# A change to a kernel

A Trainium2 kernel in raw Bass. Each change is traced through the code before it is run; then its result is given, and at the end why.

## The inputs

From the reference program:

~~~python
D_MODEL = 1024
BATCH = 1
SEQ = 256
DEPTH = 2
DA_HEADS = 4
DA_HEAD_DIM = 64
DA_WIDTH = DA_HEADS * 2 * DA_HEAD_DIM
CONV_CH = 512
CONV_WIDTH = 31
SB_HEADS = 8
SB_HEAD_DIM = 64
SB_WIDTH = SB_HEADS * SB_HEAD_DIM
N_BRANCH = 3
Q_BLOCK = 128
ROPE_THETA = 10000.0
MAX_POS_OFFSET = 1024
EPS = 1e-6
NEG_INF = -1e30
IN_SIZES = (DA_WIDTH, DA_WIDTH, DA_WIDTH, 2 * CONV_CH, SB_WIDTH, SB_WIDTH, SB_WIDTH, N_BRANCH * D_MODEL)
IN_COLS = sum(IN_SIZES)
IN_SPLITS = tuple(int(v) for v in np.cumsum(IN_SIZES)[:-1])
N_EXPERTS = 64
TOP_K = 8
N_GROUPS = 8
TOPK_GROUPS = 4
EXPERT_FF = 256
SHARED_FF = 256
ROUTED_SCALE = 2.5
EXPERT_BLOCK = 128
CTX_LEN = 256
GRID_W = 64
N_EVEN = (DEPTH + 1) // 2
N_ODD = DEPTH // 2
M_HEADS = 4
M_HEAD_DIM = D_MODEL // M_HEADS
M_WIDTH = M_HEADS * M_HEAD_DIM
M_CHUNK = 128
M_CONV = 3
P_WINDOWS = (2, 4, 8, 16)
P_GROUPS = len(P_WINDOWS)
P_GROUP_DIM = D_MODEL // P_GROUPS
P_WIDTH = P_GROUPS * P_GROUP_DIM
AB_WIDTH = M_WIDTH + P_WIDTH
def setup_inputs(seed=0):
    out = dict(first_inputs(seed))
    for name, value in second_inputs(seed + 1).items():
        if name != "x":
            out[name + "_2"] = value
    return out
def setup_inputs(seed=0):
    import zlib
    import numpy as np
    out = dict(_drawn_inputs(seed))
    spreads = {}
    factors = {'norm_mix_g': 4.078,
     'qn_g': 5.141,
     'kn_g': 6.735,
     'lam_q1': 4.167,
     'lam_k1': 6.063,
     'subln_g': 4.576,
     'b_dw': 5.315,
     'conv_ln_g': 6.273,
     'conv_ln_b': 8.0,
     'b_proj_b': 5.381,
     'g_pre_2': 3.778,
     'g_post_2': 7.163,
     'ab_mnorm_2': 22.421,
     'ab_pool_scale_2': 8.0,
     'c_sink_2': 64.0,
     'lam_q2': 2.858}
    for name, (base, spread) in spreads.items():
        noise = np.random.default_rng([zlib.crc32(name.encode()), seed]).standard_normal(out[name].shape)
        drawn = base * np.exp(spread * noise) if base else spread * noise
        out[name] = __import__('jax').numpy.asarray(drawn.astype(out[name].dtype))
    for name, factor in factors.items():
        out[name] = (out[name] * factor).astype(out[name].dtype)
    return out
~~~

## The kernel

This version passes the check below. Parts that the changes do not touch are left out, as marked.

~~~python
import math
from contextlib import ExitStack
import numpy as np
import concourse.bass as bass
from concourse import mybir
F32 = mybir.dt.float32
I32 = mybir.dt.int32
U32 = mybir.dt.uint32
ALU = mybir.AluOpType
ACT = mybir.ActivationFunctionType
AX = mybir.AxisListType.X
P = 128
D = 1024
# ... lines 14 to 35 left out
HEADS = (slice(0, 64), slice(64, P))
BOTH = (slice(0, SLOTS), slice(SLOTS, P))
# ... lines 38 to 41 left out
def passes():
    out, at = [], {1: FIXED, 2: FIXED + ALONE, 4: NARROW}
    for p, n in enumerate(ORDER):
# ... lines 45 to 49 left out
        out.append([(first + u, slice(u * w, (u + 1) * w)) for u in range(n)])
# ... lines 51 to 55 left out
def make_consts():
    p = np.arange(P)
    cols = []
    at = [0]
    def add(name, a):
# ... lines 61 to 63 left out
        cols.append(a)
# ... lines 65 to 79 left out
    add("eps", np.full((P, 1), EPS))
# ... lines 81 to 84 left out
    before = np.where(p[:, None] < p[None, :], 0.0, NEG)
# ... lines 86 to 119 left out
    return np.ascontiguousarray(np.concatenate(cols, 1))
class Signal:
    def __init__(self, sem, name, table, ps):
        self.sem, self.name, self.table, self.ps, self.n = sem, name, table, ps, 0
# ... lines 124 to 134 left out
    def all(self):
        return self.sem, self.n
class Kit:
    def __init__(self, nc, ctx, I, consts, out):
        self.nc, self.ctx, self.I, self.consts, self.out = nc, ctx, I, consts, out
        self.te, self.ac, self.ve, self.gp, self.sp = nc.tensor, nc.scalar, nc.vector, nc.gpsimd, nc.sync
        self.ev, self.ps = {}, {}
        self.pe = Signal(self.sem("matmul_done"), "pe", self.ev, self.ps)
        self.act = Signal(self.sem("act_done"), "act", self.ev, self.ps)
        self.dve = Signal(self.sem("dve_done"), "dve", self.ev, self.ps)
        self.pool = Signal(self.sem("pool_done"), "pool", self.ev, self.ps)
# ... lines 146 to 151 left out
        self.s_par, self.s_out = self.sem("params_landed"), self.sem("out_written")
# ... lines 153 to 156 left out
        self.items, self.flat = [], {}
# ... lines 158 to 174 left out
class Program:
    def __init__(self, gen):
        self.gen, self.need, self.over = gen, None, False
    def go(self, K):
        if self.over or (self.need is not None and self.need not in K.ev):
            return False
        try:
            while self.need is None or self.need in K.ev:
                self.need = self.gen.send(None if self.need is None else K.ev[self.need])
# ... lines 184 to 186 left out
def run(K, programs, lasting=()):
# ... lines 188 to 208 left out
def meet(K, eng, own, name, wait=True):
    K.ev[("end", name, own.name)] = own.all()
# ... lines 211 to 220 left out
    def __init__(self, K, at=0):
        self.K, self.at = K, at
# ... lines 223 to 232 left out
def memory(K):
    nc, ctx = K.nc, K.ctx
    late = CONST_COLS["band"][0]
    K.cst = K.sb("cst", [P, late + 2048])
    K.cst_place = K.cst[:, late:late + 2048]
    K.ring_t = K.sb("ring", [P, UNITS * UNIT])
    K.x_halves = K.sb("xT", [P, 2, 8, 256])
    K.xT = K.x_halves[:, 1]
    K.hT = K.sb("hT", [P, 4096])
    K.par = K.sb("par", [P, 938])
    K.by_rank = [K.sb("by_rank", [P, EXPERTS])[:, :].bitcast(I32)] * LAYERS
    K.ar = K.sb("ar", [P, AR_COLS])
    K.banks = [ctx.enter_context(nc.psum_tensor(f"ps{i}", [P, 512], F32)) for i in range(8)]
    K.wdw = [K.sb(f"wdw{l}", [P, 124]) for l in range(LAYERS)]
    K.pmisc = K.sb("pmisc", [P, P])
    K.cosT, K.sinT = K.sb("cosT", [P, 256]), K.sb("sinT", [P, 256])
    K.landed = [K.sem(f"ring_landed{i}") for i in range(2 * UNITS)]
    K.mod_kept = [nc.dram_tensor(f"mod_kept{i}", (8, D), F32).ap() for i in range(4)]
    K.s_more = [[K.sem(f"more_landed{l}{i}") for i in range(2)] for l in range(LAYERS)]
    K.more = [[Signal(K.sem(f"more_{n}{l}"), n, K.ev, K.ps) for n in ("pe", "act", "dve")] for l in range(LAYERS)]
    K.h = K.hT[:, 0:2048].rearrange("p (k t) -> p k t", k=8)
    K.merged = K.hT[:, 2048:4096].rearrange("p (k t) -> p k t", k=8)
    K.ident, K.ones = C(K, "ident"), C(K, "ones")
# ... lines 256 to 261 left out
    K.craw = col(24).rearrange("p (c k) -> p c k", c=3)
    K.cact = col(24).rearrange("p (c k) -> p c k", c=3)
    K.bmod = [col(48).rearrange("p (j k) -> p j k", j=6) for _ in range(LAYERS)]
    K.bmod2 = [col(24).rearrange("p (j k) -> p j k", j=3) for _ in range(2)]
    K.gmix, K.gffn, K.gpre, K.gpost = [[col(8) for _ in range(2)] for _ in range(4)]
    K.brow = [col(64) for _ in range(LAYERS)]
    K.bgate, K.sink = col(4), col(16)
    K.mods = [col(48).rearrange("p (c j k) -> p c j k", c=1, j=6) for _ in range(LAYERS)]
    K.mods2 = [col(48).rearrange("p (c j k) -> p c j k", c=2, j=3) for _ in range(2)]
    K.neglam, K.sublnS = [[col(1) for _ in range(LAYERS)] for _ in range(2)]
    K.lams, K.lexp = col(4), col(4)
    K.amix, K.affn = [[col(8) for _ in range(LAYERS)] for _ in range(2)]
    K.sc2, K.gt2 = [[col(16).rearrange("p (s k) -> p s k", s=2) for _ in range(2)] for _ in range(2)]
    K.e_x, K.t_x = [[col(MORE)] * LAYERS for _ in range(2)]
    K.e_int = [col(1).bitcast(I32) for _ in range(LAYERS)]
    K.n_int = [col(1).bitcast(I32) for _ in range(LAYERS)]
    K.ctx_st = col(4)
def C(K, name):
    o, n = CONST_COLS[name]
    return K.cst[:, o:o + n]
def k_major(flat, n, k=8):
    return flat[:, 0:k * n].rearrange("p (k n) -> p k n", k=k)
# ... lines 284 to 303 left out
def ring_plan(K):
    I = K.I
    def cols(key, w, c0, n, units):
        src = w.rearrange("(p k) n -> p k n", k=8)[:, :, c0:c0 + n]
        K.plan(key, units, [(lambda f: k_major(f, n), src)])
    def gate(l, b):
        for q in range(2):
            cols(("in", l, 4 + b, q), I["w_in"][l], (4 + b) * D + q * 512, 512, 2)
    def half(key, w, q):
        src = w.rearrange("(k p) n -> p k n", k=8)[:, 4 * q:4 * q + 4, :]
        K.plan(key, 2, [(lambda f: k_major(f, D, 4), src)])
# ... lines 315 to 317 left out
    def shared(l):
        K.plan(("up", l, EXPERTS), 2, [(lambda f: f[:, 0:UNIT], I["ws1"][l].rearrange("(p k) f -> p (k f)", k=8)),
                                       (lambda f: f[:, UNIT:2 * UNIT], I["ws3"][l].rearrange("(p k) f -> p (k f)", k=8))])
        K.plan(("down", l, EXPERTS), 1, [(lambda f: k_major(f, D, 2), I["ws2"][l].rearrange("(j p) n -> p j n", j=2))])
# ... lines 322 to 346 left out
    def mod(name, l, j):
        for q in range(2):
            cols((name, l, j, q), I["w_mod" if name == "mod" else "w_mod_2"][l], j * D + q * 512, 512, 2)
    for j in (1, 0):
        mod("mod", 0, j)
    for l in range(LAYERS):
        if l == 1:
            mod(*early_parts(l)[0])
        for n, b in enumerate((1, 2, 0, 3)):
            for q in range(2):
                cols(("in", l, b, q), I["w_in"][l], b * D + q * 512, 512, 2)
# ... lines 358 to 370 left out
        cols(("router", l), I["w_router"][l], 0, EXPERTS, 1)
# ... lines 372 to 374 left out
    cols(("gates",), abw, 7 * D, 16, 1)
    rows(("poolw",), I["ab_pool_w_2"][0].rearrange("g c d -> (g c) d"), 8, 1)
    for g in range(4):
        cols(("pin", g), abw, 5 * D + g * 256, 256, 1)
        cols(("pgate", g), abw, 6 * D + g * 256, 256, 1)
    for h in range(4):
        for n, b in (("q", 0), ("k", 1), ("v", 2), ("o", 3), ("z", 4)):
            cols((n, h), abw, b * D + h * 256, 256, 1)
    for j in (1, 0):
        rows(("about", j), I["ab_w_out_2"][0, j * D:(j + 1) * D, :], 8, 4)
    cw = I["c_w_in_2"][0]
    for j in range(4):
        cols(("cq", j), cw, j * 256, 256, 1)
    cols(("ckv",), cw, D, 512, 2)
    cols(("cz",), cw, D + 512, D, 4)
    rows(("cout",), I["c_w_out_2"][0], 8, 4)
    pos, live, base = 0, [], None
    K.loads = []
    def ring(key, pos, units, parts):
# ... lines 394 to 396 left out
        K.flat[key] = K.ring_t[:, pos * UNIT:(pos + units) * UNIT]
        K.loads.append((key, [("used", *x[2]) for x in under], [(dst(K.flat[key]), src) for dst, src in parts]))
        return pos + units
    for key, units, parts, place in K.items:
        if place is None:
            pos, base = ring(key, pos if pos + units <= UNITS else 0, units, parts), None
        elif not isinstance(place[0], str):
            K.flat[key] = place[0]
# ... lines 405 to 409 left out
            ring(key, 2 * ((base + 4) % 5) + place[1], units, parts)
        else:
            ring(key, UNITS - 1, units, parts)
def expert_weights(K, l, e, name, k):
    w = K.I[name][l][bass.ds(e, 1), :, :]
    return w.rearrange("a (p k) f -> p (a k f)", k=k)
def sp_program(K):
    sp, landed = K.sp, K.landed
    sp.dma_start(K.cst[:, 0:FIRST], K.consts[:, 0:FIRST]).then_inc(K.s_first, 16)
    sp.dma_start(K.xin, K.I["x"][0].rearrange("(i p) d -> p i d", p=P)).then_inc(K.s_x, 16)
    sp.dma_start(K.bmod[0], K.I["b_mod"][0].rearrange("(j p k) -> p j k", j=6, k=8)).then_inc(K.s_part, 16)
    sp.dma_start(K.gmix[0], by_feature(K.I["norm_mix_g"][0])).then_inc(K.s_part, 16)
    counts, expert = [0] * len(landed), {}
    for n, (key, under, parts) in enumerate(K.loads):
        if key[0] == "up" and FIXED <= key[2] < EXPERTS:
            sp.wait_ge(*(yield ("ranked", key[1])))
            expert[key[1:]] = sp.value_load(K.by_rank[key[1]][0:1, key[2]:key[2] + 1], min_val=0, max_val=EXPERTS - 1)
        for event in under:
            sp.wait_ge(*(yield event))
        k = n % len(landed)
        for dst, src in parts:
            if key[0] in ("up", "down") and key[2] < EXPERTS:
                src = expert_weights(K, key[1], expert.get(key[1:], key[2]), *src)
            sp.dma_start(dst, src).then_inc(landed[k], 16)
            counts[k] += 16
# ... lines 435 to 443 stand in the diff
    K.posf, K.ang, K.rn, K.wrap = [arena(256) for _ in range(4)]
    K.rt0 = arena(2, 1024)
    K.xin = K.hT[:, 0:2048].rearrange("p (i d) -> p i d", i=2)
    I = K.I
    K.misc, at = [], 0
    K.misc_rows = []
    def row(key, src):
        nonlocal at
        n = src.shape[0]
        K.misc_rows.append((K.rows[at:at + n, 2, 0:src.shape[1]], src))
        K.misc.append((key, at, n))
        at += n
    row("conv", I["ab_conv_2"][0].rearrange("j (c q) -> (j c) q", q=P))
    for l in range(LAYERS):
        for n in ("b_dw", "conv_ln_g", "conv_ln_b", "b_proj_b"):
            row((n, l), I[n][l].rearrange("(c q) -> c q", q=P))
        row(("subln_g", l), I["subln_g"][l].rearrange("(c q) -> c q", q=P))
    row("mnorm", I["ab_mnorm_2"][0].rearrange("(c q) -> c q", q=P))
    row("pscale", I["ab_pool_scale_2"][0].rearrange("(c q) -> c q", q=P))
    for l in range(LAYERS):
        for n in ("qn_g", "kn_g"):
            src = I[n][l].rearrange("(c q) -> c q", c=1)
            K.misc_rows.append((K.rows[at:at + 1, 2, 64:128], src))
            row((n, l), src)
    K.n_rows = at
    K.PM = {k: K.pmisc[:, o:o + n] for k, o, n in K.misc}
def act_params(K):
    ac, I = K.ac, K.I
# ... lines 472 to 475 left out
def pool_params(K):
    I = K.I
    K.gp.wait_ge(*(yield ("ring", "mod", 0, 1, 1)))
    def load(dst, src, slow=False):
        K.gp.dma_start(dst, src, allow_slow_non_contiguous=slow).then_inc(K.s_par, 16)
# ... lines 481 to 503 left out
    K.ev["params",] = (K.s_par, K.n_par)
# ... lines 505 to 508 left out
def pe_mod_rows(K, name, l, j, col, only=None):
    te = K.te
    for q in range(2):
        w = k_major(K.flat[name, l, j, q], 512)
# ... lines 513 to 559 left out
def pe_mod_later(K, l, n0, n1, bank=None):
    for name, q, j in later_parts(l)[n0:n1]:
        col = first_cond(K) if name == "mod" else (lambda kk: K.cact2[:, kk, :])
        yield from pe_mod_rows(K, name, q, j, col, only=bank)
# ... lines 564 to 567 left out
def pool_mods(K, l, n0, n1):
    gp, parts = K.gp, early_parts(l) + later_parts(l)
    for n in range(n0, min(n1, len(parts))):
# ... lines 571 to 578 left out
        K.ev["mod_kept", *key] = (K.s_kept, K.n_kept)
        gp.wait_ge(*K.ev["mod_kept", *key])
        gp.dma_start(col[:, 0:r, :], kept[0:r, :].rearrange("r (p k) -> p r k", k=8)).then_inc(K.s_col, 16)
        K.ev["mod_col", *key] = (K.s_col, K.n_kept)
def dve_mod_sum(K, dst, src, bias, key):
    ve = K.ve
    ve.tensor_reduce(dst, src, AX, ALU.add).then_inc(*K.dve())
    ve.wait_ge(*K.dve.all())
    ve.tensor_tensor(dst, dst, bias, ALU.add).then_inc(*K.dve(*key))
# ... lines 588 to 627 left out
    ac = K.ac
# ... lines 629 to 658 left out
    ac = K.ac
# ... lines 660 to 667 left out
def dve_tables(K):
    ve, own = K.ve, K.dve.all
# ... lines 670 to 680 left out
    ve.tensor_scalar(ang, K.posf, C(K, "inv"), None, ALU.mult).then_inc(*K.dve())
# ... lines 682 to 712 left out
def act_norm_sum(K, tag, c0, n, sq, r, before, table=True):
    ac = K.ac
# ... lines 715 to 717 left out
    for k in range(0, 8, 2):
        for key in before(k):
            ac.wait_ge(*(yield key))
        ac.activation(sq[:, k:k + 2, :], K.xT[:, k:k + 2, :], ACT.Square).then_inc(*K.act("sq", tag, k))
    ac.wait_ge(*(yield ("norm_sum", tag)))
    ac.activation(r, K.ps["norm_sum", tag][:, 0:n], ACT.Ln, bias=C(K, "eps"), scale=1.0 / D).then_inc(*K.act())
    ac.wait_ge(*K.act.all())
    ac.activation(r, r, ACT.Exp, scale=-0.5).then_inc(*K.act("rstd", tag))
def act_norm_shift(K, tag, n, h, shift):
    for k in range(8):
        for s in range(n // 256):
            seg = slice(s * 256, (s + 1) * 256)
            K.ac.wait_ge(*(yield ("normed", tag, k, s)))
            K.ac.activation(h[:, k, seg], h[:, k, seg], ACT.Identity,
                            bias=shift[s][:, k:k + 1]).then_inc(*K.act("h", tag, k, s))
def act_norm(K, tag, c0, n, h, shift, sq, r, before, table=True):
# ... lines 734 to 742 left out
def dve_norm(K, tag, c0, n, h, scale, r):
    ve = K.ve
    assert (c0, n) == (256, 256)
    ve.wait_ge(*(yield ("rstd", tag)))
    for k in range(8):
        for s in range(n // 256):
            seg = slice(s * 256, (s + 1) * 256)
            ve.scalar_tensor_tensor(h[:, k, seg], K.xT[:, k, :], scale[s][:, k:k + 1],
                                    r[:, seg], ALU.mult, ALU.mult).then_inc(*K.dve("normed", tag, k, s))
def dve_scale(K, dst, part, gain):
    K.ve.scalar_tensor_tensor(dst, part, 1.0, gain, ALU.add, ALU.mult).then_inc(*K.dve())
def layer_memory(K):
    arena = Arena(K)
    K.sq8, K.r1 = arena(8, 256), arena(256)
    arena = Arena(K)
    K.qR, K.kR = arena(4, 256), arena(4, 256)
    K.va, K.vc = arena(2, 512), arena(2, 512)
    K.hpad, K.acc = arena(4, 286), arena(4, 256)
    K.qc, K.kc = K.merged[:, 0:4, :], K.merged[:, 4:8, :]
    keep = arena.at
    K.q_raw, K.q_sq, K.q_t1, K.q_r = [[arena(2, 256) for _ in range(2)] for _ in range(4)]
    arena = Arena(K, keep)
    K.oa, K.oc = arena(4, 256), arena(4, 256)
    K.diff = [dict(s=arena(2, 256), a=arena(256), st=arena(8), at=arena(3, P), o=arena(256)) for _ in range(2)]
    K.stick_z, K.stick_e = [[arena(384) for _ in range(2)] for _ in range(2)]
    K.lnm, K.lnr = arena(256), arena(256)
    K.rt1 = [arena(1024) for _ in range(2)]
    K.mcol = [arena(8, 8) for _ in range(6)]
    room = arena(256)
    K.mcol += [room[:, n * 64:(n + 1) * 64].rearrange("p (a b) -> p a b", a=8) for n in range(4)]
    K.cact2 = room.rearrange("p (a b) -> p a b", a=8)
    K.gate_a = K.x_halves[:, 0]
    K.ob = K.hpad[:, :, 0:256]
    arena = Arena(K)
    K.f_y, K.sg = [arena(256) for _ in range(3)], arena(8, 256)
def mix_ready(K, l):
    return (lambda k: ()) if l == 0 else (lambda k: (("res", l - 1, k), ("res", l - 1, k + 1)))
def in_halves(K, l, b):
    return [k_major(K.flat["in", l, b, q], 512) for q in range(2)]
# ... lines 782 to 848 left out
def pe_turning(K, l, it):
# ... lines 850 to 852 left out
    te.matmul(bs[:, :], C(K, "blk64"), K.q_sq[it % 2], start=True, stop=True).then_inc(*K.pe("q_ss", l, it, ps=bs))
    bw = yield from K.bank(("q_sin", l, it))
    te.matmul(bw[:, :], C(K, "swap_half"), K.q_raw[it % 2], start=True, stop=True).then_inc(*K.pe("q_sw", l, it, ps=bw))
def act_projections(K, l):
    ac = K.ac
# ... lines 858 to 884 left out
    for it in range(4):
        gain = K.PM["qn_g" if it < 2 else "kn_g", l]
        ac.wait_ge(*(yield ("q_ps", l, it)))
        ps = K.ps["q_ps", l, it][:, :].rearrange("p (c t) -> p c t", c=2)
# ... lines 889 to 893 left out
        ac.activation(K.q_raw[it % 2], ps, ACT.Copy, scale=gain).then_inc(*K.act("q_raw", l, it))
        ac.activation(K.q_sq[it % 2], ps, ACT.Square).then_inc(*K.act("q_sq", l, it))
# ... lines 896 to 907 left out
def dve_conv(K, l, n0, n1):
    ve = K.ve
    for n in range(n0, n1):
# ... lines 911 to 915 left out
        else:
            ve.wait_ge(*K.ev["conv", l, n - 4])
# ... lines 918 to 921 left out
    ve, own = K.ve, K.dve.all
# ... lines 923 to 965 left out
    gp = K.gp
# ... lines 967 to 976 left out
def pe_diff(K, l, heads, banks):
    te, M, n = K.te, K.diff[heads[0]], 0
    for hd in heads:
        for i in range(2):
            w = (i + 1) * P
            for mp in range(2):
                b = yield from K.bank(("d_s", l, hd, i, mp), only=banks[n % 2])
                n += 1
                rows = slice(mp * 64, mp * 64 + 64)
# ... lines 986 to 1007 left out
def act_diff(K, l, heads):
    ac, M = K.ac, K.diff[heads[0]]
    s, st, at = M["s"], M["st"], M["at"]
    for hd in heads:
        for i in range(2):
# ... lines 1013 to 1015 left out
            for mp in range(2):
                ac.activation(s[:, mp, 0:w], s[:, mp, 0:w], ACT.Exp, bias=st[:, 2 + mp:3 + mp],
                              accum_out=st[:, 4 + mp:5 + mp]).then_inc(*K.act("d_exp", l, hd, i, mp))
# ... lines 1019 to 1025 left out
        ac.activation(M["o"], K.ps["d_pv", l, hd][:, 0:256], ACT.Square).then_inc(*K.act("d_sq", l, hd))
# ... lines 1027 to 1030 left out
        ac.activation(M["a"], K.ps["d_ss", l, hd][:, 0:256], ACT.Ln, bias=C(K, "eps"),
                      scale=1.0 / P).then_inc(*K.act())
        ac.wait_ge(*K.act.all())
        ac.activation(M["a"], M["a"], ACT.Exp, scale=-0.5).then_inc(*K.act("d_rstd", l, hd))
        yield PAUSE
def dve_diff(K, l, heads):
    ve, own, M = K.ve, K.dve.all, K.diff[heads[0]]
    s, st, a = M["s"], M["st"], M["a"]
    mask = C(K, "causal")
# ... lines 1040 to 1069 left out
def pe_stick(K, l, own_bank, banks):
    te, z, e = K.te, K.stick_z, K.stick_e
    for c in range(4):
        for u in range(2):
# ... lines 1074 to 1076 left out
            rows = slice(u * 64, u * 64 + 64)
# ... lines 1078 to 1082 left out
        for u in range(2):
            b = yield from K.bank(("s_log", l, c, u), only=banks[u])
            te.wait_ge(*(yield ("s_l", l, c, u)))
            te.matmul(b[:, 256:384], C(K, "from_s"), e[u][:, 256:384], start=True, stop=True)
            te.matmul(b[:, 0:P], C(K, "from_s"), e[u][:, 0:P], start=True, stop=True)
            products(te, b[:, P:256], [(C(K, "from_s"), e[u][:, P:256]),
# ... lines 1089 to 1099 left out
def act_stick(K, l):
    ac, z, e = K.ac, K.stick_z, K.stick_e
    for c in range(4):
# ... lines 1103 to 1108 left out
        for u in range(2):
            ac.wait_ge(*K.ev["s_abs", l, c, u])
            ac.activation(e[u], e[u], ACT.Exp, scale=-1.0).then_inc(*K.act("s_exp", l, c, u))
        for u in range(2):
            ac.wait_ge(*K.ev["s_exp", l, c, u])
            ac.activation(e[u], e[u], ACT.Ln, bias=K.ones[:, 0:1]).then_inc(*K.act("s_ln", l, c, u))
# ... lines 1115 to 1121 left out
def dve_stick(K, l):
    ve, z, e = K.ve, K.stick_z, K.stick_e
    for c in range(4):
        yield PAUSE
        for u in range(2):
# ... lines 1127 to 1129 left out
            ve.scalar_tensor_tensor(z[u], K.ps["s_qk", l, c, u][:, 0:384], 0.125, C(K, "before"), ALU.mult,
# ... lines 1131 to 1151 left out
def act_conv(K, l):
    ac = K.ac
    yield from pause(9)
    ac.wait_ge(*(yield ("c_sum", l)))
    ac.activation(K.lnm, K.ps["c_sum", l][:, 0:256], ACT.Copy, scale=1.0 / 512).then_inc(*K.act("c_mean", l))
    yield from pause(2)
    ac.wait_ge(*(yield ("c_centred", l)))
    ac.activation(K.ob, K.acc, ACT.Square).then_inc(*K.act("c_sq", l))
    yield from pause(2)
    ac.wait_ge(*(yield ("c_ss", l)))
    ac.activation(K.lnr, K.ps["c_ss", l][:, 0:256], ACT.Ln, bias=C(K, "eps"), scale=1.0 / 512).then_inc(*K.act())
    ac.wait_ge(*K.act.all())
    ac.activation(K.lnr, K.lnr, ACT.Exp, scale=-0.5).then_inc(*K.act("c_rstd", l))
def dve_conv_end(K, l):
    ve = K.ve
# ... lines 1167 to 1227 left out
def pe_merge(K, l):
    te, h = K.te, K.h
    K.ev["end", ("branches", l), "pe"] = K.pe.all()
    ready = (("d_oa", l, 2), ("d_oa", l, 3)), (("c_ob", l, 3),), (("s_oc", l, 3),)
    for br, o in enumerate((K.oa, K.ob, K.oc)):
# ... lines 1233 to 1242 left out
        w = k_major(K.flat["proj", l, br], D, 4)
# ... lines 1244 to 1255 left out
    w = [k_major(K.flat["out", l, q], D, 4) for q in range(2)]
# ... lines 1257 to 1267 left out
def act_merge(K, l):
    ac = K.ac
# ... lines 1270 to 1273 left out
    for c in range(4):
        ac.activation(K.ob[:, c, :], K.acc[:, c, :], ACT.Silu, bias=K.PM["conv_ln_b", l][:, c:c + 1],
                      scale=K.PM["conv_ln_g", l][:, c:c + 1]).then_inc(*K.act("c_ob", l, c))
# ... lines 1277 to 1287 left out
    ve, own, n = K.ve, K.dve.all, 0
# ... lines 1289 to 1319 left out
def pool_merge(K, l):
    K.ev["end", ("branches", l), "pool"] = K.pool.all()
    yield from pool_mods(K, l, len(early_parts(l)) + BESIDE, 16)
def moe_memory(K):
    arena = Arena(K)
    K.mk, K.posm = arena(2, 64), arena(2, 64)
    K.count, K.below = arena(1), arena(P)
    K.tok_w = arena(2, 64, 2)
    K.slot, K.slot_row = arena(PASSES + 1, 2), arena(GATHERED).bitcast(U32)
    K.posm_r, K.tok_w_r, K.count_r, K.order = arena(2, 64), arena(2, 64, 2), arena(1), arena(64)
    K.listed = arena(2, 4)
    keep = arena.at
    K.sc, K.bi, K.rep = arena(2, 64), arena(2, 64), arena(2, 64)
    K.s8, K.gs8, K.rank = arena(16, 8), arena(2, 8), arena(2, 8)
    K.cmp1, K.cmp2 = arena(2, 8, 8), arena(2, 8, 8)
    K.top8, K.den = arena(2, 8), arena(2)
    arena = Arena(K, keep + 1024)
    K.f_s, K.wT = [arena(2, P) for _ in range(2)], [arena(256) for _ in range(2)]
    u_g = arena(512)
    K.u_b, K.g_b, K.o_b, K.t_b = u_g[:, 0:256], u_g[:, 256:512], arena(1024), arena(256)
    K.more_at, K.more_tok_w = arena(2, 2), arena(2, 2, 2)
    K.x_g = arena(1024)
    K.more_one = K.x_g[:, 512:640].rearrange("p (b e) -> p b e", b=2)
    K.more_pick = K.x_g[:, 0:512].rearrange("p (b a n) -> p b a n", b=2, a=2)
    K.wbuf = [[arena(2, 2048), arena(2048)], [arena(2, 2048), K.hT[:, 0:2048]]]
    arena = Arena(K, keep)
    K.x_b = arena(8, P)
    K.gs, K.ss = [K.o_b[:, n:n + 512].rearrange("p (j t) -> p j t", j=2) for n in (0, 512)]
    K.hx = K.hT[:, 2048:4096].rearrange("p (i d) -> p i d", i=2)
    K.y_s = K.hT[:, 0:2048].rearrange("p (i d) -> p i d", i=2)
    K.hx_rows = K.nc.dram_tensor("hx_rows", (256, D), F32).ap()
# ... lines 1351 to 1362 left out
def weights_up(K, l, e):
    return K.flat["up", l, e][:, 0:2 * UNIT].rearrange("p (m k f) -> p m k f", m=2, k=8)
def weights_down(K, l, e, j, q):
    return k_major(K.flat["down", l, e], D, 2)[:, j, q * 512:(q + 1) * 512]
def pe_moe_start(K, l):
    te, h = K.te, K.h
    yield from pe_norm(K, ("ffn", l), 256, K.sq8)
    w = k_major(K.flat["router", l], EXPERTS)
# ... lines 1371 to 1404 left out
    w2 = k_major(K.flat["down", l, EXPERTS], D, 2)
# ... lines 1406 to 1436 left out
def pe_lists_ranked(K, l):
# ... lines 1438 to 1440 left out
    products(te, b[:, 256:320], [(C(K, "row")[0:64, 0:1].to_broadcast([64, P]), perm)])
# ... lines 1442 to 1463 left out
def dve_moe_start(K, l):
# ... lines 1465 to 1478 left out
    tri8 = C(K, "tri8").rearrange("p (a b) -> p a b", a=8)
# ... lines 1480 to 1515 left out
    for i in range(2):
        ve.tensor_scalar(mk[:, i, :], mk[:, i, :], den[:, i:i + 1], 2.5, ALU.mult, ALU.mult).then_inc(*K.dve())
        ve.tensor_copy(K.tok_w[:, i, :, 0], C(K, "token")[:, i:i + 1].to_broadcast([P, 64])).then_inc(*K.dve())
# ... lines 1519 to 1524 left out
    ve.tensor_tensor(K.below, K.ones, C(K, "from_s"), ALU.subtract).then_inc(*K.dve("chosen", l))
# ... lines 1526 to 1533 left out
def dve_ranks(K, l):
    ve, own, ps = K.ve, K.dve.all, K.ps["ranks", l]
    key, mine = K.key_row[0:64, :], K.count_r[0:64, :]
    ve.scalar_tensor_tensor(key, ps[0:64, 192:256], 64.0, C(K, "ahead_row")[0:64, :], ALU.mult,
                            ALU.add).then_inc(*K.dve("counted", l))
    ve.scalar_tensor_tensor(mine, K.count[0:64, :], 64.0, C(K, "ahead")[0:64, :], ALU.mult, ALU.add).then_inc(*K.dve())
# ... lines 1540 to 1544 left out
    ve.tensor_scalar(K.perm[0:64, :], C(K, "iota")[0:64, 0:64], mine, None, ALU.is_equal).then_inc(*K.dve("perm", l))
def dve_ranked(K, l):
# ... lines 1547 to 1552 left out
    for i in range(2):
        ve.tensor_copy(K.tok_w_r[:, i, :, 0], C(K, "token")[:, i:i + 1].to_broadcast([P, 64])).then_inc(*K.dve())
# ... lines 1555 to 1558 left out
def pe_slots(K, l, p, b, at):
# ... lines 1560 to 1562 left out
    for r, cols in PASS[p]:
        for i in range(2):
            ins = te.matmul(b[cols, at:at + 2], s[:, i, cols], tok_w[:, i, r, :], start=(i == 0), stop=(i == 1))
# ... lines 1566 to 1589 left out
def pe_up(K, l, p):
# ... lines 1591 to 1596 left out
    for kk in range(8):
        for r, cols in PASS[p]:
            ins = te.matmul(b[cols, :], K.x_b[:, kk, cols], weights_up(K, l, r)[:, :, kk, :], start=(kk == 0),
# ... lines 1600 to 1615 left out
def pe_down(K, l, p):
# ... lines 1617 to 1619 left out
    for q in range(2):
# ... lines 1621 to 1623 left out
        for j in range(2):
            for r, cols in PASS[p]:
                ins = te.matmul(b[cols, :], K.t_b[:, j * P + cols.start:j * P + cols.stop], weights_down(K, l, r, j, q),
# ... lines 1627 to 1689 left out
def act_ctx(K, p):
    ac, st = K.ac, K.ctx_st
    if p == CTX_AT:
        ac.wait_ge(*(yield ("ring", "ctx")))
        ac.wait_ge(*(yield ("used", "down", 1, K.where[1]["ctx_squares"][1])))
        for i in range(2):
            ac.activation(K.hc[:, 4 * i:4 * i + 4, :], K.ctx_raw[:, i, :].rearrange("p (k t) -> p k t", k=4), ACT.Square,
                          accum_out=st[:, i:i + 1]).then_inc(*K.act("ctx_sq", i))
# ... lines 1698 to 1700 left out
    if p in (CTX_AT + 3, CTX_AT + 4):
        for n in (2 * (p - CTX_AT - 3), 2 * (p - CTX_AT - 3) + 1):
            ac.wait_ge(*(yield ("ctx_turned", n)))
            for k in (2 * n, 2 * n + 1):
                ac.activation(K.hc[:, k, :], K.ps["ctx_turned", n][:, (k % 2) * 256:(k % 2) * 256 + 256], ACT.Identity,
                              bias=K.mods2[0][:, 0, 0, k:k + 1], scale=K.sc2[0][:, 0, k:k + 1]).then_inc(*K.act("ctx_h", k))
def dve_ctx(K, p):
    ve, st = K.ve, K.ctx_st
    if p == CTX_AT + 1:
        ve.wait_ge(*(yield ("ctx_sq", 1)))
        ve.tensor_scalar(st[:, 2:4], st[:, 0:2], 1.0 / D, EPS, ALU.mult, ALU.add).then_inc(*K.dve())
# ... lines 1712 to 1744 left out
def dve_select(K, l, p):
# ... lines 1746 to 1750 left out
    for r, cols in PASS[p]:
        for i in range(2):
            ve.tensor_scalar(s[:, i, cols], C(K, "iota")[:, 0:cols.stop - cols.start], posm[:, i, r:r + 1], None,
# ... lines 1754 to 1763 left out
def weights_turned(K, dve, p, w):
    K.ve.wait_ge(*dve.all())
    K.ve.tensor_scalar(w, C(K, "token_row"), K.slot[:, p, 0:1], K.slot[:, p, 1:2], ALU.is_equal, ALU.mult).then_inc(*dve())
def choose(K, dve, lists, x0, s):
    ve, iota = K.ve, C(K, "iota")[:, 0:SLOTS]
# ... lines 1769 to 1771 left out
    for b in range(2):
        x, n = x0 + b, slice(b * SLOTS, (b + 1) * SLOTS)
        ve.tensor_scalar(one[:, b], iota, e_x[:, x:x + 1], None, ALU.is_equal).then_inc(*dve())
        ve.tensor_copy(K.more_tok_w[:, b, :, 0], C(K, "token")).then_inc(*dve())
# ... lines 1776 to 1787 left out
def dve_listing(K, l):
    ve, own = K.ve, K.dve.all
    nb, t1, se, nrow, over = K.nb, K.t1, K.se, K.nrow[0:MORE, :], K.over[0:MORE, :]
    row = C(K, "row")[0:MORE, :]
    found, first, none, t2 = [K.listed[0:MORE, n, 0:1] for n in range(2)] + [K.listed[0:MORE, n, 1:2] for n in range(2)]
    ve.wait_ge(*own())
    ve.tensor_tensor(K.count_r[0:64, :], K.count_r[0:64, :], C(K, "spare")[0:64, :], ALU.add).then_inc(*K.dve())
# ... lines 1795 to 1820 left out
    ve.tensor_scalar(over, C(K, "iota")[0:MORE, 0:EXPERTS], found, None, ALU.is_equal).then_inc(*K.dve())
# ... lines 1822 to 1887 left out
def pool_experts(K, l):
# ... lines 1889 to 1894 left out
    for p in range(1, GATHERED):
# ... lines 1896 to 1900 left out
        K.ev["gathered", l, p] = (K.s_gather, K.n_gather)
# ... lines 1902 to 1906 left out
def sp_load_more(K, l, x):
    sp = K.sp
    e = sp.value_load(K.e_int[l][x:x + 1, 0:1], min_val=0, max_val=EXPERTS - 1)
    a, b = K.wbuf[x % 2]
    for dst, n, k in ((a[:, 0, :], "w1", 8), (a[:, 1, :], "w3", 8), (b, "w2", 2)):
        src = K.I[n][l][bass.ds(e, 1), :, :].rearrange("a (p k) f -> p (a k f)", k=k)
        sp.dma_start(dst, src).then_inc(K.s_more[l][x % 2], 16)
    return K.s_more[l][x % 2], 48 * (x // 2 + 1)
def more_blocks(K, l):
    for sig in (K.pe, K.act, K.dve):
        K.sp.wait_ge(*sig.all())
    total = K.nc.values_load(K.n_int[l][0:1, 0:1], min_val=0, max_val=MORE)
    def chain(x0):
        with K.nc.If(total > x0):
            for x in (x0, x0 + 2):
# ... lines 1922 to 1924 left out
                for eng in (K.te, K.ac, K.ve, K.gp, K.sp):
# ... lines 1926 to 1933 left out
def pe_beyond(K, l, x, landed):
# ... lines 1935 to 1961 left out
    for q, bank in enumerate((o0, o1)):
        for j in range(2):
            for u in range(2):
                w2 = k_major(K.wbuf[u][1], D, 2)
# ... lines 1966 to 2021 left out
def second_memory(K):
# ... lines 2023 to 2036 left out
    K.dif = [arena(2, 512) for _ in range(2)]
    K.pool_gate = [arena(512) for _ in range(2)]
    arena = Arena(K, keep)
    K.vaug = arena(4, 257)
    K.qT, K.kT = arena(2, 512), arena(2, 512)
    K.oh = K.kT.rearrange("p a t -> p (a t)").rearrange("p (j e) -> p j e", j=4)
    K.zT = K.qT
    K.hs, K.upad = arena(4, 256), arena(2, 258)
    causal, recip = CONST_COLS["causal"][0], CONST_COLS["recip"][0]
    K.dm = [K.ym[:, 7, :].rearrange("p (j t) -> p j t", j=4),
            K.cst[:, causal:causal + 512].rearrange("p (j t) -> p j t", j=4)]
    rows, more = [arena(512) for _ in range(4)], K.cst[:, recip:recip + 768]
    K.Cd = [[(rows[0], 0), (rows[1], 0), (more[:, 0:256], 256), (more[:, 512:640], 384)],
            [(rows[2], 0), (rows[3], 0), (more[:, 640:768], 256), (more[:, 256:512], 256)]]
    K.stt, K.ss8 = arena(4, 4), arena(8)
    arena = Arena(K, after_y)
    K.ab_gain, _, K.h_tok = arena(2, 1024), arena(512), [arena(1024) for _ in range(2)]
    K.ab_add, K.ab_sq = arena(1024), arena(1024)
    K.ab_st = arena(4, 8)
    flat = K.x_halves.rearrange("p s k t -> p (s k t)")
    K.x_tok, K.ctx_tok = [flat[:, n:n + 2048].rearrange("p (i d) -> p i d", i=2) for n in (0, 2048)]
    arena = Arena(K)
    K.aq, K.az, K.ao = arena(8, 256), arena(8, 256), arena(8, 256)
    K.ak, K.av, K.akd = arena(2, 512), arena(4, 256), arena(4, 512)
    K.at1 = [arena(256) for _ in range(2)]
# ... lines 2062 to 2067 stand in the diff
    return a.rearrange("p (s t) -> p s t", s=2)
def dve_scales2(K, l):
    for q in range(2):
        dve_scale(K, K.sc2[l][:, q, :], K.mods2[l][:, q, 1, :], K.gpre[l])
        K.ve.tensor_tensor(K.gt2[l][:, q, :], K.mods2[l][:, q, 2, :], K.gpost[l], ALU.mult).then_inc(*K.dve())
    K.dve.also("scales2", l)
    K.ve.wait_ge(*K.dve.all())
def pe_scan(K):
    te, h = K.te, K.h2
    w = K.flat["gates",][:, 0:128].rearrange("p (k n) -> p k n", k=8)
    b = yield from K.bank(("g16",))
    te.wait_ge(*(yield ("ring", "gates")))
    products(te, b[0:16, :], [(w[:, kk, :], h[:, kk, :]) for kk in range(8)]).then_inc(*K.pe("g16_ps", ps=b))
    K.pe.also("used", "gates")
    yield from pause(2)
    for t in range(4):
        b = yield from K.bank(("gate_rows", t))
        if t == 0:
            te.wait_ge(*(yield ("g16",)))
        te.matmul(b[0:4, :], K.ident[0:16, 4 * t:4 * t + 4], K.g16[0:16, :], start=True,
                  stop=True).then_inc(*K.pe("gate_rows_ps", t, ps=b))
        yield PAUSE
    for d in range(2):
        yield from pause(5)
        b = yield from K.bank(("ecol", d))
# ... lines 2093 to 2098 left out
def act_scan(K):
# ... lines 2100 to 2104 left out
    for t in range(4):
        ac.wait_ge(*(yield ("gate_rows_ps", t)))
        ac.activation(K.gates[0:4, t, :], K.ps["gate_rows_ps", t][0:4, :], ACT.Identity,
                      bias=K.bgate[0:4, t:t + 1]).then_inc(*K.act("gate_rows", t))
        yield PAUSE
    for d in range(2):
# ... lines 2111 to 2115 left out
        ac.activation(e, e, ACT.Exp, scale=-1.0).then_inc(*K.act())
        yield PAUSE
        ac.wait_ge(*K.act.all())
        ac.activation(e, e, ACT.Ln, bias=K.ones[0:4, 0:1]).then_inc(*K.act("log_f", d))
# ... lines 2120 to 2161 left out
def pe_pools(K):
    te, h = K.te, K.h2
    begun = {}
    for name, tag in (("pin", "pool_in"), ("pgate", "pool_gate")):
        w = k_major(K.flat[name, 0], 256)
# ... lines 2167 to 2174 left out
    pw = k_major(K.flat["poolw",], 256)
    for g in range(4):
        w = k_major(K.flat["pin", g], 256)
        for c in range(2):
            if g == 0:
                b, cols = begun["pin", c], slice(256, 512)
            else:
                b, cols = (yield from K.bank(("pool_in", g, c))), slice(0, 512)
            if c == 0 and g > 0:
                te.wait_ge(*(yield ("ring", "pin", g)))
            for kk in range(8):
                if g == 0 and c == 0:
                    te.wait_ge(*(yield ("h", ("second", 0), kk, 0)))
                ins = te.matmul(b[:, cols], w[:, kk, c * P:(c + 1) * P], h[:, kk, cols], start=(kk == 0), stop=(kk == 7))
# ... lines 2189 to 2195 left out
        w = k_major(K.flat["pgate", g], 256)
        for c in range(2):
            if g == 0:
                b, cols = begun["pgate", c], slice(256, 512)
            else:
                b, cols = (yield from K.bank(("pool_gate", g, c))), slice(0, 512)
            if c == 0 and g > 0:
                te.wait_ge(*(yield ("ring", "pgate", g)))
            products(te, b[:, cols], [(w[:, kk, c * P:(c + 1) * P], h[:, kk, cols])
# ... lines 2205 to 2242 left out
def dve_pools(K):
# ... lines 2244 to 2247 left out
    for g in range(4):
        for c in range(2):
# ... lines 2250 to 2263 left out
            recip = C(K, "recip")[:, g * 256:(g + 1) * 256].unsqueeze(1).to_broadcast([P, 2, 256])
# ... lines 2265 to 2314 left out
def pe_project(K, n, hd, c):
    w = k_major(K.flat[n, hd], 256)
# ... lines 2317 to 2323 left out
def pe_outer(K, hd):
    te, h = K.te, K.h2
    w = k_major(K.flat["o", hd], 256)
# ... lines 2327 to 2334 left out
    w = k_major(K.flat["z", hd], 256)
    te.wait_ge(*(yield ("ring", "z", hd)))
    for c in range(2):
        b = yield from K.bank(("z_gate", hd, c), only=6 + c)
        for half in range(2):
            cols = slice(half * 256, half * 256 + 256)
            products(te, b[:, cols], [(w[:, kk, c * P:(c + 1) * P], h[:, kk, cols])
# ... lines 2342 to 2352 left out
def pe_tokens(K):
    for i in range(2):
        for k0 in (0, 4):
            b = yield from K.bank(("x_tok", i, k0), only=4 + 2 * i + k0 // 4)
# ... lines 2357 to 2359 left out
def act_tokens(K):
    K.ac.wait_ge(*(yield ("x_back", 1, 4)))
    for i in range(2):
        for k0 in (0, 4):
            dst = K.x_tok[:, i, :].rearrange("p (d k) -> p k d", k=8)[:, k0:k0 + 4, :]
            K.ac.activation(dst, K.ps["x_back", i, k0][:, :].rearrange("p (k t) -> p k t", k=4),
                            ACT.Copy).then_inc(*K.act("x_tok", i, k0))
def pe_heads(K):
# ... lines 2368 to 2371 left out
    for hd in range(4):
# ... lines 2373 to 2378 left out
        w = k_major(K.flat["v", hd], 256)
# ... lines 2380 to 2421 left out
def act_heads(K):
# ... lines 2423 to 2425 left out
    for hd in range(4):
# ... lines 2427 to 2442 left out
        for d in range(2):
# ... lines 2444 to 2447 left out
            for i, rest in enumerate(taken(d)):
                bias = K.acol[:, i, d, hd:hd + 1]
                ac.activation(decayed(K, d, i, i * P, (i + 1) * P), K.dm[d][:, i, :], ACT.Exp, bias=bias).then_inc(*K.act())
                for r0, r1 in rest:
                    ac.activation(decayed(K, d, i, r0, r1), ps[:, r0:r1], ACT.Exp, bias=bias).then_inc(*K.act())
# ... lines 2453 to 2468 left out
        for j in range(4):
            ac.activation(K.oh[:, j, :], K.hs[:, j, :], ACT.Square,
                          accum_out=K.ss8[:, j:j + 1]).then_inc(*K.act("hs_sq", hd, j))
# ... lines 2472 to 2480 left out
def dve_heads(K):
# ... lines 2482 to 2484 left out
    for hd in range(4):
# ... lines 2486 to 2500 left out
        for d in range(2):
            tri = C(K, "tri_f" if d == 0 else "tri_b").unsqueeze(1).to_broadcast([P, 4, P])
# ... lines 2503 to 2551 left out
def of_about(t):
    c = (2, 3, 0, 1)[t] * P
    return slice(c, c + P)
def pe_about_half(K, t, j):
    y, w = (K.ym, K.yp)[j], k_major(K.flat["about", j], D)
# ... lines 2557 to 2592 left out
def act_about_norm(K, t):
    ac, st = K.ac, K.ab_st[:, t, :]
    for q in range(2):
        ac.wait_ge(*(yield ("ab_ps", t, q)))
        ac.activation(K.ab_sq[:, q * 512:(q + 1) * 512], K.ps["ab_ps", t, q][:, :], ACT.Square,
                      accum_out=st[:, q:q + 1]).then_inc(*K.act("ab_sq", t, q))
    ac.wait_ge(*(yield ("ab_sum", t)))
    ac.activation(st[:, 3:4], st[:, 2:3], ACT.Ln, bias=C(K, "eps"), scale=1.0 / D).then_inc(*K.act())
    ac.wait_ge(*K.act.all())
    ac.activation(st[:, 3:4], st[:, 3:4], ACT.Exp, scale=-0.5).then_inc(*K.act("ab_rstd", t))
def act_next_norm(K, t):
    ac, st = K.ac, K.ab_st[:, t, :]
    for q in range(2):
        ac.wait_ge(*(yield ("ab_new", t, q)))
    ac.wait_ge(*K.act.all())
    ac.activation(K.ab_sq, tokens_of(K, t), ACT.Square, accum_out=st[:, 4:5]).then_inc(*K.act())
    ac.wait_ge(*K.act.all())
    ac.activation(st[:, 5:6], st[:, 4:5], ACT.Ln, bias=C(K, "eps"), scale=1.0 / D).then_inc(*K.act())
    ac.wait_ge(*K.act.all())
    ac.activation(st[:, 5:6], st[:, 5:6], ACT.Exp, scale=-0.5).then_inc(*K.act("next_rstd", t))
def tokens_of(K, t):
    return K.x_tok[:, t, :] if t < 2 else K.ctx_tok[:, t - 2, :]
def act_next_h(K, s):
    for n in (0, 2):
        K.ac.wait_ge(*(yield ("h_turned2", s, n)))
        for k in (2 * n, 2 * n + 1):
            src = K.ps["h_turned2", s, n][:, (k % 2) * 256:(k % 2) * 256 + 256]
            K.ac.activation(K.h2[:, k, s * 256:(s + 1) * 256], src, ACT.Identity, bias=K.mods2[1][:, s, 0, k:k + 1],
                            scale=K.sc2[1][:, s, k:k + 1]).then_inc(*K.act("h", ("second", 1), k, s))
# ... lines 2622 to 2638 left out
def dve_about_norm(K, t):
# ... lines 2640 to 2646 left out
    for q in range(2):
        cols = slice(q * 512, (q + 1) * 512)
        if t > 0:
            ve.wait_ge(*(yield ("ab_new", t - 1, q)))
        ve.scalar_tensor_tensor(K.ab_add[:, cols], K.ps["ab_ps", t, q][:, :], st[:, 3:4], K.ab_gain[:, s, cols], ALU.mult,
# ... lines 2652 to 2667 left out
def pool_about(K):
# ... lines 2669 to 2671 left out
    for n, dst in ((1, K.ab_gain[:, 1, :]), (0, K.ab_gain[:, 0, :]), (2, K.gain.rearrange("p q d -> p (q d)"))):
        gp.dma_start(dst, K.gain_row[n].partition_broadcast(P)).then_inc(K.s_gains[n], 16)
    for t in range(4):
        if t == 2:
            gp.wait_ge(K.s_tok, 16)
        for q in range(2):
            cols = slice(q * 512, (q + 1) * 512)
            x = tokens_of(K, t)[:, cols]
            gp.wait_ge(*(yield ("ab_scaled", t, q)))
            gp.tensor_tensor(x, x, K.ab_add[:, cols], ALU.add).then_inc(*K.pool("ab_new", t, q))
def pe_attention_start(K):
    te, h = K.te, K.h2
    hx = h[:, :, 256:512]
    for n in range(8):
        w = k_major(K.flat["cq", n // 2], 256)
# ... lines 2687 to 2700 left out
    w = k_major(K.flat["ckv",], 512)
# ... lines 2702 to 2716 left out
def pe_swap(K, n):
    b = yield from K.bank(("a_sin", n))
    K.te.wait_ge(*(yield ("aq", n) if n < 8 else ("ak", n - 8)))
    K.te.matmul(b[:, 0:256], C(K, "swap_pair"), turned_pairs(K)[n], start=True, stop=True).then_inc(*K.pe("a_sw", n, ps=b))
# ... lines 2721 to 2744 left out
def dve_attention_start(K):
    ve = K.ve
    for n, dst in enumerate(turned_pairs(K)):
# ... lines 2748 to 2753 left out
        ve.tensor_tensor(t1, K.ps["a_sw", n][:, 0:256], C(K, "ax_sin"), ALU.mult).then_inc(*K.dve("a_sin", n))
# ... lines 2755 to 2757 left out
def pool_attention_start(K):
    K.gp.wait_ge(K.s_late, 16)
    for n, dst in enumerate(turned_pairs(K)):
        K.gp.wait_ge(*(yield ("a_sw", n)))
        K.gp.tensor_tensor(dst, dst, C(K, "ax_cos"), ALU.mult).then_inc(*K.pool("a_cos", n))
def pe_gate_z(K):
    te, hx = K.te, K.h2[:, :, 256:512]
    w = k_major(K.flat["cz",], D)
# ... lines 2766 to 2777 left out
def act_gate_z(K):
    ac = K.ac
    for ch in range(8):
# ... lines 2781 to 2785 left out
        ac.activation(K.at1[ch % 2], ps, ACT.Exp, scale=-1.0).then_inc(*K.act())
# ... lines 2787 to 2802 left out
def pe_half(K, i, own_bank, bk):
    te, M = K.te, K.head[i]
    s, p, cols = M["s"], M["p"], slice(i * P, (i + 1) * P)
    for ch in range(8):
# ... lines 2807 to 2813 left out
        for u in range(2):
            rows = HEADS[u]
            te.matmul(b[u][:, :], K.aq[rows, ch, cols], K.akd[rows, kv, :], start=True,
# ... lines 2817 to 2834 left out
def act_half(K, i):
    ac, M = K.ac, K.head[i]
    s, p, st = M["s"], M["p"], M["st"]
    for ch in range(8):
        yield from pause(3)
        ac.wait_ge(*(yield ("a_max", ch, i)))
        for u in range(2):
            if u == 0 and ch > 0:
                ac.wait_ge(*(yield ("a_turned", ch - 1, i, 1)))
            ac.activation(s[:, u, :], K.ps["a_qk", ch, i, u][:, :], ACT.Exp, bias=st[:, 1, u:u + 1], scale=0.125,
                          accum_out=st[:, 2, u:u + 1]).then_inc(*K.act("a_exp", ch, i, u))
# ... lines 2846 to 2849 left out
        ac.activation(s[:, 1, :], s[:, 1, :], ACT.Copy, scale=st[:, 5, 1:2]).then_inc(*K.act("a_w", ch, i, 1))
# ... lines 2851 to 2859 left out
def dve_half(K, i):
    ve, own, M = K.ve, K.dve.all, K.head[i]
    s, st = M["s"], M["st"]
    band = C(K, "band")[:, i * P:(i + 1) * P]
    far = slice(256 + (1 - i) * P, 256 + (2 - i) * P)
    for ch in range(8):
# ... lines 2866 to 2871 left out
        for u in range(2):
            ve.wait_ge(*K.ev["a_s", ch, i, u])
# ... lines 2874 to 2889 left out
        cols = slice(i * P, (i + 1) * P)
        ve.tensor_tensor(K.ao[:, ch, cols], K.az[:, ch, cols], K.ps["a_pv", ch, i][:, 0:P],
# ... lines 2892 to 2904 left out
                    yield from end
        rounds += 1
        if rounds % 2 == 1:
            yield from step(gates)
    while (yield from step(gates)):
        pass
def pe_attention(K):
    yield from heads_side_by_side(pe_half(K, 0, 4, (0, 1)), pe_half(K, 1, 5, (2, 3)), pe_gate_z(K), pe_output(K, 0, (6, 7)))
    yield from pe_output(K, 1, (0, 1))
def pe_output(K, i, banks):
    w = k_major(K.flat["cout",], D)
    if i == 0:
        K.te.wait_ge(*(yield ("ring", "cout")))
    for q in range(2):
        b = yield from K.bank(("out", i, q), only=banks[q])
        pairs = [(K.ao[:, c, i * P:(i + 1) * P], w[:, c, q * 512:(q + 1) * 512]) for c in range(8)]
        if q == 0:
            K.te.wait_ge(*(yield ("ao", 6, i)))
        products(K.te, b[:, :], pairs[:7], last=False)
        if q == 0:
            K.te.wait_ge(*(yield ("ao", 7, i)))
        products(K.te, b[:, :], pairs[7:], first=False).then_inc(*K.pe("y_ps", i, q, ps=b))
    if i == 1:
        K.pe.also("used", "cout")
def act_output(K, i):
# ... lines 2930 to 2959 stand in the diff
        yield from act_output(K, i)
def dve_attention(K):
    ve = K.ve
    ve.tensor_scalar(K.neg_sink, K.sink, -1.0, None, ALU.mult).then_inc(*K.dve())
    yield from heads_side_by_side(dve_half(K, 0), dve_half(K, 1), dve_gate_z(K), pause(0))
    for i in range(2):
# ... lines 2966 to 2973 stand in the diff
    yield from pe_merge(K, l)
    yield from pe_moe_start(K, l)
    yield from pe_experts(K, l)
    yield from meet(K, K.te, K.pe, ("experts", l))
def act_layer(K, l):
    yield from act_projections(K, l)
    yield from act_branches(K, l)
    yield from act_merge(K, l)
    yield from act_moe_start(K, l)
    yield from act_experts(K, l)
    yield from meet(K, K.ac, K.act, ("experts", l))
def dve_layer(K, l):
    yield from dve_projections(K, l)
    yield from dve_branches(K, l)
    yield from dve_merge(K, l)
    yield from dve_moe_start(K, l)
    yield from dve_experts(K, l)
    yield from meet(K, K.ve, K.dve, ("experts", l))
def pool_layer(K, l):
    yield from pool_projections(K, l)
    yield from pool_branches(K, l)
    yield from pool_merge(K, l)
    yield from pool_experts(K, l)
    yield from meet(K, K.gp, K.pool, ("experts", l))
def pe_second(K):
# ... lines 2999 to 3044 left out
def kernel(**inputs):
# ... lines 3046 to 3056 left out
    out = nc.dram_tensor("out_0", (1, 256, D), F32, kind="ExternalOutput").ap()
# ... lines 3058 to 3060 left out
~~~

## The check

Each version is built for the chip and then run in the instruction-level simulator with its race detector on. The run must end, and the outputs must be finite and agree with the reference within bounds. A version can fail by a data race, a semaphore race, a deadlock, NaN or inf, wrong values, a read of memory that it has not written, or a refusal by the build. The simulator fills memory that was never written with NaN and refuses most reads of bytes that still belong to an earlier tile.

## Change 1, to the kernel above

~~~diff
--- before.py
+++ after.py
@@ -435,9 +435,10 @@
         K.ev[("ring", *key)] = (landed[k], counts[k])
     for i in range(2):
         for q in range(2):
+            cols = slice(q * 512, (q + 1) * 512)
             sp.wait_ge(*(yield ("out", i, q)))
-        sp.dma_start(K.out[0, i * P:(i + 1) * P, :], K.ay[:, i, :]).then_inc(K.s_out, 16)
-    sp.wait_ge(K.s_out, 32)
+            sp.dma_start(K.out[0, i * P:(i + 1) * P, cols], K.ay[:, i, cols]).then_inc(K.s_out, 16)
+    sp.wait_ge(K.s_out, 64)
 def start_memory(K):
     arena = Arena(K, 10360)
     K.rows, K.lamrow, K.posi = arena(3, P), arena(8, 64), arena(256)
@@ -2062,6 +2063,7 @@
     K.head = [dict(s=arena(2, 512), p=arena(2, 4, P), st=arena(8, 2)) for _ in range(2)]
     K.neg_sink = arena(16)
     K.gain, K.an = arena(2, 512), arena(2, 4)
+    K.squares = flat[:, 2048:2560]
     K.gain_row = K.nc.dram_tensor("gain_row", (3, D), F32).ap()
     K.ay = K.hT[:, 0:2048].rearrange("p (i d) -> p i d", i=2)
 def segments(a):
@@ -2930,30 +2932,34 @@
     ac, an = K.ac, K.an[:, i, :]
     for q in range(2):
         ac.wait_ge(*(yield ("y_ps", i, q)))
-        ac.activation(K.ay[:, i, q * 512:(q + 1) * 512], K.ps["y_ps", i, q][:, :], ACT.Square,
-                      accum_out=an[:, q:q + 1]).then_inc(*K.act("y_sq", i, q))
+        if q == 1:
+            ac.wait_ge(*K.ev["y_sq", i, 0])
+        ac.activation(K.squares, K.ps["y_ps", i, q][:, :], ACT.Square, accum_out=an[:, q:q + 1]).then_inc(*K.act("y_sq", i, q))
     ac.wait_ge(*(yield ("y_sum", i)))
-    ac.activation(an[:, 3:4], an[:, 2:3], ACT.Ln, bias=C(K, "eps"), scale=1.0 / D).then_inc(*K.act())
+    ac.wait_ge(*K.act.all())
+    ac.activation(an[:, 3:4], an[:, 1:2], ACT.Ln, bias=an[:, 2:3], scale=1.0 / D).then_inc(*K.act())
     ac.wait_ge(*K.act.all())
     ac.activation(an[:, 3:4], an[:, 3:4], ACT.Exp, scale=-0.5).then_inc(*K.act("y_rstd", i))
 def dve_output(K, i):
     ve, an = K.ve, K.an[:, i, :]
     if i == 0:
         ve.wait_ge(K.s_gains[2], 16)
-    ve.wait_ge(*(yield ("y_sq", i, 1)))
-    ve.tensor_tensor(an[:, 2:3], an[:, 0:1], an[:, 1:2], ALU.add).then_inc(*K.dve("y_sum", i))
+    for q in range(2):
+        if q == 1:
+            ve.wait_ge(*(yield ("y_sq", i, 0)))
+            ve.scalar_tensor_tensor(an[:, 2:3], an[:, 0:1], 1.0 / D, C(K, "eps"), ALU.mult,
+                                    ALU.add).then_inc(*K.dve("y_sum", i))
+        ve.wait_ge(*(yield ("y_ps", i, q)))
+        ve.tensor_tensor(K.ay[:, i, q * 512:(q + 1) * 512], K.ps["y_ps", i, q][:, :], K.gain[:, q, :],
+                         ALU.mult).then_inc(*K.dve("y", i, q))
+    for q in range(2):
+        ve.wait_ge(*(yield ("ab_new", i, q)))
+    ve.wait_ge(*K.dve.all())
     ve.wait_ge(*(yield ("y_rstd", i)))
     for q in range(2):
-        ve.scalar_tensor_tensor(K.ay[:, i, q * 512:(q + 1) * 512], K.ps["y_ps", i, q][:, :], an[:, 3:4], K.gain[:, q, :],
-                                ALU.mult, ALU.mult).then_inc(*K.dve("y", i, q))
-    y = K.ay[:, i, 512:1024]
-    ve.wait_ge(*(yield ("ab_new", i, 1)))
-    ve.wait_ge(*K.dve.all())
-    ve.tensor_tensor(y, y, K.x_tok[:, i, 512:1024], ALU.add).then_inc(*K.dve("out", i, 1))
-def pool_output(K, i):
-    y = K.ay[:, i, 0:512]
-    K.gp.wait_ge(*(yield ("y", i, 0)))
-    K.gp.tensor_tensor(y, y, K.x_tok[:, i, 0:512], ALU.add).then_inc(*K.pool("out", i, 0))
+        y = K.ay[:, i, q * 512:(q + 1) * 512]
+        ve.scalar_tensor_tensor(y, y, an[:, 3:4], K.x_tok[:, i, q * 512:(q + 1) * 512], ALU.mult,
+                                ALU.add).then_inc(*K.dve("out", i, q))
 def act_attention(K):
     yield from heads_side_by_side(act_half(K, 0), act_half(K, 1), act_gate_z(K), pause(0))
     for i in range(2):
@@ -2966,8 +2972,6 @@
         yield from dve_output(K, i)
 def pool_attention(K):
     yield from pool_gate_z(K)
-    for i in range(2):
-        yield from pool_output(K, i)
 def pe_layer(K, l):
     yield from pe_projections(K, l)
     yield from pe_branches(K, l)
~~~

### Trace

1. Hunks in diff order.
- `sp_program`: the store splits into four DMAs of `[128, 512]`, one per `("out", i, q)`, and the last wait goes from 32 to 64 on `K.s_out`.
- `second_memory`: `K.squares = flat[:, 2048:2560]`, a new name for bytes of `K.x_halves`.
- `act_output`: both Squares now write `K.squares`; a wait on `y_sq i 0` comes before the second. Ln takes `an[:, 1:2]` with bias `an[:, 2:3]`, after `K.act.all()`.
- `dve_output`: `y_sum` becomes `an0/D + eps`. A product of PSUM and `K.gain` goes to `K.ay` right after `y_ps`, and a final scale-and-add with `K.x_tok` covers both halves.
- `pool_output` and its calls are removed.

2. Store count. Trips (i,q) = (0,0), (0,1), (1,0), (1,1) each give 16, so 64. `sp.wait_ge(K.s_out, 64)` needs all four in full. Only the total is waited on, so several DMAs in flight on one semaphore do no harm. Source `K.ay[:, i, cols]` and destination `K.out[0, i*P:(i+1)*P, cols]` are both `[128, 512]` with contiguous rows. Every output column is covered once.

3. Who produces `("out", i, q)`? Formerly Pool gave q=0 and DVE gave q=1. Now `.then_inc(*K.dve("out", i, q))` gives both, and the waits go with it. Nothing printed still waits on a Pool `out`. Pool's old wait on `("y", i, 0)` went with its function. No waiter is orphaned.

4. `K.squares` bytes. `flat` is `K.x_halves` as 4096 columns and is not rebound in the printed lines before the new use. Columns 2048:2560 are `ctx_tok[:, 0, 0:512]`. Is that still live? `act_next_norm` reads `tokens_of(K, 2)` and Pool adds into it at t=2. Their results feed the `h2` columns that the attention projections use, and `y_ps` waits on `("ao", 7, i)` downstream of those. Printed final reads use only `K.x_tok`, columns 0:2048. The reader that fills `h_tok` lies in lines left out; it too precedes the turned `h2`. No live overlap is shown.

5. Write-after-write on `K.squares`. For (0,0) then (0,1), `ac.wait_ge(*K.ev["y_sq", i, 0])` orders them. From (0,1) to (1,0), `ac.wait_ge(*K.act.all())` before Ln at i=0 covers it. For (1,0) to (1,1) the first wait serves again. The Square's main output is never read.

6. `K.ay` is `hT[:, 0:2048]`, now first written by DVE. Could PE still be reading the normed input there? Each `ao` multiplies `az`, so `("ao", 7, i)` follows all eight gates, and both q products complete only after that wait, q=1 by PE queue order. DVE waits `y_ps` before it writes. The gate reads are finished by then.

7. Arithmetic of the statistic. Ln evaluates `an1/D + (an0/D + eps)`, the same mean square plus eps; Exp at -0.5 gives the reciprocal root. The output is `(y*gain)*rstd + x`, the same product in another order. `an1` is settled by `K.act.all()`, `an2` by `("y_sum", i)`, and `an0` for DVE by `("y_sq", i, 0)`. `C(K, "eps")` is `[P, 1]`, legal as a tensor input, and the old Ln read it at this same stage.

8. Cycle of waits? ACT (i,0) needs only `y_ps`. DVE then makes `y_sum` from `y_sq i 0`. ACT reaches Ln after its second Square. DVE reaches the final add after `y_rstd`. PE waits on neither engine between q=0 and q=1 beyond the `ao` events. The chain is open-ended; no deadlock.

9. DVE operands. The product takes one PSUM input and one SBUF input, legal. `K.gain` is guarded by `ve.wait_ge(K.s_gains[2], 16)`. The final op reads `y` and `K.x_tok`, both from partition 0, with the per-partition scalar `an[:, 3:4]`, in place on the same addresses. `ve.wait_ge(*K.dve.all())` covers the read of products just written, and `("ab_new", i, q)` covers both halves of `x_tok`.

10. PSUM banks. For i=0 the banks are 6 and 7, for i=1 banks 0 and 1. After `y_ps 0 0`, ACT issues `ac.activation(K.squares, K.ps["y_ps", i, q][:, :], ACT.Square, ...)` on bank 6, all 128 partitions. DVE, also after nothing but `ve.wait_ge(*(yield ("y_ps", i, q)))`, issues `ve.tensor_tensor(K.ay[...], K.ps["y_ps", i, q][:, :], K.gain[:, q, :], ...)` on bank 6, all 128 partitions. Does any wait order the two? DVE's wait on `("y_sq", i, 0)` sits in the `q == 1` branch, after its q=0 product. ACT waits on no DVE event before `y_sum`. Nothing does.

11. The same for q=1. DVE waits `y_sq i 0` and `y_ps i 1`, then reads bank 7. ACT waits `y_sq i 0` and `y_ps i 1`, then squares bank 7. Again both are released by the same events. At i=1 banks 0 and 1 repeat the pattern.

12. Is read against read harmless? The Trainium skill's PSUM page says no: two different engines on one bank and quadrant at once raise `PSUM_COLLISION`, ScalarE read with VectorE read included, and the colliding readers mostly get wrong data. The removed code had DVE read the bank only after `y_rstd`, which follows both Squares; that ordering is gone. The page does not tell how the simulator treats two reads, so some doubt stays.

13. Bank release. `("out", i, q)` follows the DVE product and, through `y_rstd`, both Squares. A later owner of the bank would be safe.

14. Weighing. Stores, counts, values and the `K.squares` overlay hold up. The remaining fault is the unordered pair of reads by ACT and DVE on one PSUM bank, first met at (0,0) on bank 6 and repeated at all four trips. The forecast is a PSUM bank conflict; a pass follows only if two reads are not counted as one.

Verdict before the run: it fails with a data race (chance of passing: 36 in 100).

### Result

The version failed with a data race.

~~~text
PsumBankConflict: PSUM bank conflict (core 0): DVE READ(ps6) and the earlier Activation READ(ps6) both use PSUM bank 6, partitions 0-31, and nothing orders them: the earlier instruction is Activation instruction #944 and engine DVE is only synchronized with Activation instructions through #943.
Prior Instruction I-23496 : ACT Activation wait:S[matmul_done]>=1017 out=[dt.float32@xT_set+2048:[[4096, 128], [1, 512]], dt.float32@ar_set+15920:[[16339, 128], [1, 1]]] in=[dt.float32@ps6_set:[[512, 128], [1, 512]], 0, 1, 0] func=ActivationFunctionType.Square  update:S[act_done]++1
Current Instruction I-23522 : DVE TensorTensor wait:S[matmul_done]>=1017 out=[dt.float32@hT_set:[[4096, 128], [1, 512]]] in=[dt.float32@ps6_set:[[512, 128], [1, 512]], dt.float32@ar_set+14896:[[16339, 128], [1, 512]]] op=AluOpType.mult  update:S[dve_done]++1
~~~

## Trying a fix

Step 10 found this. Activation #944, instruction I-23496, is the Square of trip (0,0); DVE's I-23522 is the product. Both carry `matmul_done` >= 1017 and use bank 6, partitions 0-31, while DVE knows Activation only through #943. DVE's product must wait for `("y_sq", i, q)` in every trip.

~~~diff
--- before.py
+++ after.py
@@ -2950,5 +2950,5 @@
             ve.scalar_tensor_tensor(an[:, 2:3], an[:, 0:1], 1.0 / D, C(K, "eps"), ALU.mult,
                                     ALU.add).then_inc(*K.dve("y_sum", i))
-        ve.wait_ge(*(yield ("y_ps", i, q)))
+        ve.wait_ge(*(yield ("y_sq", i, q)))
         ve.tensor_tensor(K.ay[:, i, q * 512:(q + 1) * 512], K.ps["y_ps", i, q][:, :], K.gain[:, q, :],
                          ALU.mult).then_inc(*K.dve("y", i, q))
~~~

Each product now follows the Square on its bank, and through it the matmul, on banks 6, 7, 0 and 1. ACT needs no DVE event before `y_sum`, and `y_sum` needs only `("y_sq", i, 0)`, so no cycle forms. Writes to `K.ay` gain ACT's ordering too. The remaining risk is a left-out late reader of the `K.squares` bytes or a left-out use of `K.s_out`; both look unlikely. Chance of passing: 88 in 100.

The patched version passed the check.

The run confirms the order in the simulator; the patched version was not run on a chip. It cures the fault and gives up the overlap of Square and product on one bank. "must wait" is too strong: ACT could wait on `("y", i, q)` instead. "needs only `("y_sq", i, 0)`" omits the q=0 product and, at i=0, `K.s_gains[2]`, both earlier in DVE's queue. The later `("y_sq", i, 0)` wait is now redundant. The risk named rested on left-out lines.

## Why change 1 failed

Two engines on one bank and quadrant need an order, reads included: the rule comes from the message and from the PSUM page. A shared wait on `("y_ps", i, q)` gives none. Before the change DVE read the bank only after `y_rstd`, which follows both Squares.

A run on the chip would go wrong if the two reads overlap: the Trainium skill's PSUM page measured ScalarE read with VectorE read as raising `PSUM_COLLISION`, with readers mostly getting wrong data.

The trace in hindsight. The verdict named the right fault. Steps 10 and 11 decided it, and both findings hold; the pairs at q=1 and at i=1 were not reported by a run, but follow from the same waits. Step 10's words "nothing but" pass over the wait on `K.s_gains[2]` at i=0, which step 9 names; that wait is on a DMA semaphore and orders nothing against the Square.

Step 12 left open whether the simulator counts two reads as a conflict; the message settles that it does. Step 4 rested partly on left-out lines for the last reader of `ctx_tok`; the patched version leaves `K.squares` as it was and passed, so the simulator raised no objection to the overlay. The store count of 64, four increments of 16, recounts correctly. The passing run showed no second fault.

To carry over. When a change moves one engine's access to a PSUM bank, check that some wait orders it against every access by another engine to the same bank and quadrant, reads included; a shared wait on the matmul orders neither reader after the other.
